# A change to a kernel

A Trainium2 kernel in Tile. Each change is traced through the code before it is run; then its result is given, and at the end why.

## The inputs

From the reference program:

~~~python
D_MODEL = 1024
BATCH = 1
SEQ = 256
DEPTH = 2
HEAD_DIM = 64
GROUP_WIDTH = D_MODEL // 2
GROUP_HEADS = GROUP_WIDTH // HEAD_DIM
RW_HEADS = GROUP_HEADS
RW_DIM = GROUP_WIDTH
DECAY_LORA = 64
AAA_LORA = 64
GATE_LORA = 128
RW_GN_EPS = 64e-5
MLA_HEADS = GROUP_HEADS
MLA_NOPE = HEAD_DIM
MLA_ROPE = HEAD_DIM // 2
MLA_V = HEAD_DIM
MLA_Q_RANK = D_MODEL // 4
MLA_KV_RANK = D_MODEL // 8
FOX_HEADS = GROUP_HEADS
FOX_DIM = GROUP_WIDTH
MOBA_HEADS = GROUP_HEADS
MOBA_DIM = GROUP_WIDTH
MOBA_BLOCK = 256
MOBA_TOPK = 3
MOBA_Q_CHUNK = 32
Q_BLOCK = 128
ROPE_THETA = 10000.0
NORM_EPS = 1e-6
D_FF = 256 * ((8 * D_MODEL // 3 + 255) // 256)
N_EXPERTS = 8
TOP_K = 2
D_EXPERT = 7 * D_MODEL // 2
RW_SIZES = (RW_DIM, RW_DIM, RW_DIM, DECAY_LORA, AAA_LORA, GATE_LORA)
RW_COLS = sum(RW_SIZES)
MLA_SIZES = (MLA_Q_RANK, MLA_KV_RANK, MLA_ROPE)
IN0_COLS = RW_COLS + sum(MLA_SIZES)
FOX_SIZES = (FOX_DIM, FOX_DIM, FOX_DIM, FOX_HEADS)
FOX_COLS = sum(FOX_SIZES)
def setup_inputs(seed: int = 0) -> dict:
    key = jax.random.key(seed)
    ks = iter(jax.random.split(key, 40))
    D = D_MODEL
    def nrm(shape, scale):
        return scale * jax.random.normal(next(ks), shape, jnp.float32)
    def gain(n):
        return 1.0 + nrm((n,), 0.05)
    return {
        'x': nrm((BATCH, SEQ, D), 1.0),
        'norm_mix_0': gain(D),
        'w_in_0': nrm((D, IN0_COLS), D ** -0.5),
        'shift_mu_0': jax.random.uniform(next(ks), (RW_COLS,), jnp.float32, 0.2, 0.8),
        'rw_w0_0': jax.random.uniform(next(ks), (RW_DIM,), jnp.float32, -6.0, -1.0),
        'rw_w2_0': nrm((DECAY_LORA, RW_DIM), DECAY_LORA ** -0.5),
        'rw_a0_0': nrm((RW_DIM,), 0.1),
        'rw_a2_0': nrm((AAA_LORA, RW_DIM), AAA_LORA ** -0.5),
        'rw_g2_0': nrm((GATE_LORA, RW_DIM), GATE_LORA ** -0.5),
        'rw_kk_0': 0.85 + nrm((RW_DIM,), 0.05),
        'rw_ka_0': 1.0 + nrm((RW_DIM,), 0.05),
        'rw_rk_0': nrm((RW_HEADS, HEAD_DIM), 0.1),
        'rw_lnx_g_0': gain(RW_DIM),
        'rw_lnx_b_0': nrm((RW_DIM,), 0.02),
        'mla_qnorm_0': gain(MLA_Q_RANK),
        'mla_wuq_0': nrm((MLA_Q_RANK, MLA_HEADS * (MLA_NOPE + MLA_ROPE)), MLA_Q_RANK ** -0.5),
        'mla_kvnorm_0': gain(MLA_KV_RANK),
        'mla_wukv_0': nrm((MLA_KV_RANK, MLA_HEADS * (MLA_NOPE + MLA_V)), MLA_KV_RANK ** -0.5),
        'w_out_0': nrm((MIX0_OUT, D), MIX0_OUT ** -0.5),
        'norm_ffn_0': gain(D),
        'ffn_wg_0': nrm((D, D_FF), D ** -0.5),
        'ffn_wu_0': nrm((D, D_FF), D ** -0.5),
        'ffn_wd_0': nrm((D_FF, D), D_FF ** -0.5),
        'norm_mix_1': gain(D),
        'w_in_1': nrm((D, IN1_COLS), D ** -0.5),
        'fox_bf_1': 3.0 + nrm((FOX_HEADS,), 0.5),
        'w_out_1': nrm((MIX1_OUT, D), MIX1_OUT ** -0.5),
        'norm_ffn_1': gain(D),
        'router_1': nrm((D, N_EXPERTS), D ** -0.5),
        'moe_wg_1': nrm((N_EXPERTS, D, D_EXPERT), D ** -0.5),
        'moe_wu_1': nrm((N_EXPERTS, D, D_EXPERT), D ** -0.5),
        'moe_wd_1': nrm((N_EXPERTS, D_EXPERT, D), D_EXPERT ** -0.5),
        'final_norm': gain(D),
    }
def setup_inputs(seed=0):
    import zlib
    import numpy as np
    out = dict(_drawn_inputs(seed))
    spreads = {}
    factors = {'rw_lnx_b_0': 4.024, 'mla_qnorm_0': 3.06}
    for name, (base, spread) in spreads.items():
        noise = np.random.default_rng([zlib.crc32(name.encode()), seed]).standard_normal(out[name].shape)
        drawn = base * np.exp(spread * noise) if base else spread * noise
        out[name] = __import__('jax').numpy.asarray(drawn.astype(out[name].dtype))
    for name, factor in factors.items():
        out[name] = (out[name] * factor).astype(out[name].dtype)
    return out
~~~

## The kernel

This version passes the check below. Parts that the changes do not touch are left out, as marked.

~~~python
import math
from contextlib import ExitStack, contextmanager
import numpy as np
import concourse.bass as bass
import concourse.tile as tile
from concourse import mybir
from concourse.bass import ds
F32 = mybir.dt.float32
F32R = mybir.dt.float32r
BF = mybir.dt.bfloat16
I32 = mybir.dt.int32
I16 = mybir.dt.int16
# ... lines 13 to 23 left out
DE = 3584
NFC = DE // 512
# ... lines 26 to 36 left out
def _consts():
# ... lines 38 to 40 left out
    same = p[:, None] // 64 == p[None, :] // 64
# ... lines 42 to 64 left out
    k = {"fold": np.concatenate([np.eye(64), np.eye(64)]).astype(f),
         "place": np.broadcast_to(np.array(PLACE, f), (128, 8)).copy(),
         "number": np.broadcast_to(e.astype(f), (128, 8)).copy()}
    return c, d, k, np.concatenate(msk, 1)
_CST, _CSL, _CSK, _MSK = _consts()
# ... lines 70 to 78 left out
_VOFF = {}
# ... lines 80 to 84 left out
def build(tc, I, out, dbg=None, upto=99):
    with ExitStack() as es:
        _build(tc, tc.nc, es, I, out, dbg or {}, upto)
def _build(tc, nc, es, I, out, dbg, upto):
    const = es.enter_context(tc.tile_pool(name="const", bufs=1))
# ... lines 90 to 94 left out
    def right(stack, name, bufs):
        return stack.enter_context(tc.tile_pool(name=name, bufs=bufs, side="right", reuse_waits="tile"))
# ... lines 97 to 106 left out
    def ps(shape, name, tag="ps"):
        return banks[tag].tile(shape, F32, name=name, tag=tag)
    @contextmanager
    def in_order(start=None):
        traced = nc.cur_bb.bb.instructions
        start = len(traced) if start is None else start
# ... lines 113 to 123 left out
    def load_pieces(src, n, piece, mid=None):
        raws = []
        for j in range(0, n, piece):
# ... lines 127 to 129 left out
            raws.append(raw[:, :w])
            if len(raws) == 2 and mid is not None:
# ... lines 132 to 138 left out
    def split_raw(raw):
# ... lines 140 to 142 left out
        split_to(hi[:, :w], lo[:, :w], raw)
        return hi[:, :w], lo[:, :w]
    def split_to(hi, lo, src):
        nc.scalar.copy(out=hi, in_=src)
        nc.vector.tensor_tensor(out=lo, in0=src, in1=hi.bitcast(F32), op=OP.subtract)
    def mm3(o, a, b, start, stop):
        nc.tensor.matmul(o, lhsT=a[0], rhs=b[0], start=start, stop=False)
        nc.tensor.matmul(o, lhsT=a[1], rhs=b[0], start=False, stop=False)
        nc.tensor.matmul(o, lhsT=a[0], rhs=b[1], start=False, stop=stop)
# ... lines 152 to 154 left out
    ident = const.tile([128, 128], F32, name="ident")
    csk = const.tile([128, NCSK], F32, name="csk")
    before = ExitStack()
# ... lines 158 to 161 left out
    def gain(k, n=D, t=None, o=0, eng=None):
        g = t if t is not None else b4([128, D], "gain")
# ... lines 164 to 178 left out
    def preload(func, after=None):
        after = eps if after is None else after.bitcast(F32)
        nc.scalar.activation(dummy, after, func, bias=eps, scale=0.0)
# ... lines 182 to 187 left out
    def late_consts(pool):
# ... lines 189 to 193 left out
        nc.gpsimd.tensor_copy(identb, ident)
# ... lines 195 to 198 left out
    class Blocks:
        def __init__(self, n, name, alloc):
            self.t = [(alloc([128, 4, S], name + "h", F32R), alloc([128, 4, S], name + "l", F32R))
                      for _ in range(-(-n // 4))]
# ... lines 203 to 210 left out
    half = (slice(0, 512), slice(512, 1024))
    def rsqrt(y, x, t):
        nc.vector.tensor_scalar(t.bitcast(I32), x.bitcast(I32), 1, None, op0=OP.logical_shift_right)
        nc.vector.tensor_scalar(y.bitcast(I32), t.bitcast(I32), -1.0, float(0x5F3759DF), op0=OP.mult, op1=OP.add)
        for _ in range(3):
# ... lines 216 to 218 left out
    def rstd(tb, junk, mid=None):
        ss = small.tile([128, 2], F32, name="ss", bufs=4)
        for q in range(2):
            o = junk[:, half[q % (junk.shape[-1] // 512)]]
            nc.scalar.activation(o, h[:, tb, half[q]], AF.Square, accum_out=ss[:, q:q + 1])
        if mid is not None:
# ... lines 225 to 228 left out
        if mid is None:
            nc.vector.reciprocal(rs, rs)
        return rs
    class Norm:
# ... lines 233 to 237 left out
        def scale(self, tb, q):
            c = half[q]
            nc.vector.scalar_tensor_tensor(self.t[tb][:, c], h[:, tb, c], self.rs, self.g[:, c],
                                           op0=OP.mult, op1=OP.mult)
        def transpose(self, tb, q, tag="ps"):
            pt = ps([128, 4, 128], "pt", tag)
            for k in range(4):
                kb = 4 * q + k
                nc.tensor.transpose(pt[:, k, :], self.t[tb][:, kb * 128:(kb + 1) * 128], ident)
            return pt
        def block(self, tb, q, tag="ps"):
            hi, lo = self.u.four(q, tok(tb))
            split_to(hi, lo, self.transpose(tb, q, tag))
    class First:
# ... lines 252 to 254 left out
        def split(self, i):
# ... lines 256 to 258 left out
            nc.scalar.copy(out=hi, in_=raw)
# ... lines 260 to 262 left out
        def run(self, N, sink, tag="ps", at=2):
            acc = [ps([128, self.n], "tp", tag) for _ in range(2)]
            for j, (i, tb) in enumerate(((0, 0), (1, 0), (2, 0), (0, 1), (1, 1), (2, 1), (3, 0), (3, 1))):
                if j == at:
                    for q in range(2):
                        N.block(1, q)
                if i not in self.w:
                    self.split(i)
                tok_step(acc, N.u, self.w[i], self.n, i, tb)
                if i == 3:
                    sink(tb, acc[tb])
    def ring_gain(k):
        return gain(k, t=wraw.tile([128, D], F32, name="raw", tag="raw"))
    def norm_tiles(stack, t=None):
        up = right(stack, "u", 4)
        if t is None:
            tp = right(stack, "un", 2)
            t = [tp.tile([128, D], F32, name="un") for _ in range(2)]
# ... lines 281 to 293 left out
    def last_down(dp, hook, N, first, ptag):
        hook.append(lambda: first and N.block(0, 0, ptag))
        for step in dp:
            if step == "tail":
# ... lines 298 to 300 left out
            if step == "first":
                break
# ... lines 303 to 308 left out
        run(dp)
# ... lines 310 to 317 left out
    def attention(att, qT, kT, vtok, scale, res, tags):
# ... lines 319 to 321 left out
        y = [b4([128, NH, 64], "yt") for _ in range(2)]
        for hh in range(NH):
# ... lines 324 to 334 left out
            nc.vector.tensor_reduce(mx[:, 0:1], sc[:, 0:128], axis=AX.X, op=OP.max)
            nc.vector.tensor_reduce(mx[:, 1:2], sc[:, 128:384], axis=AX.X, op=OP.max)
# ... lines 337 to 345 left out
            for b in range(3):
                nc.tensor.transpose(pt[:, b * 128:(b + 1) * 128], P[:, b * 128:(b + 1) * 128], ident)
            PT = att.tile([128, 384], F32, name="PTs")
            if j % 2:
                nc.scalar.copy(out=PT, in_=pt)
# ... lines 351 to 364 left out
        for tb in range(2):
            pt = ps([128, 4, 128], "pt", tP)
            yf = y[tb].rearrange("p h v -> p (h v)")
            for k in range(4):
                nc.tensor.transpose(pt[:, k, :], yf[:, k * 128:(k + 1) * 128], ident)
            hi, lo = y_.four(0, tok(tb))
            split_to(hi, lo, pt)
            yield
        res.append(y_)
    def down_proj(src, nk, y, func=None, tag="acc", hook=(), ahead=0):
# ... lines 375 to 380 left out
        acc = [[ps([128, 512], "acc", tag) for _ in range(2)] for _ in range(2)]
        steps = [(k, tb) for k in range(nk - tail) for tb in range(2)]
        steps += [(k, tb) for tb in range(2) for k in range(nk - tail, nk)]
        for k, tb in steps:
# ... lines 385 to 387 left out
            if k == nk - tail and tb == 0 and func is not None:
                preload(func, y(nk - 1)[0][:, 0:1])
            for q in range(2):
                c = half[q]
                mm3(acc[tb][q], a, (w[k][0][:, c], w[k][1][:, c]), k == 0, k == nk - 1)
# ... lines 393 to 400 left out
    def tok_step(acc, u, w, n, i, tb):
        for k in range(2):
            kb = 2 * i + k
            c = slice(k * n, (k + 1) * n)
            mm3(acc[tb], u(kb, tok(tb)), (w[0][:, c], w[1][:, c]), kb == 0, kb == 7)
    due = []
    def tok_proj(src, n, u, sink, tag="ps"):
        sp = stream(src, 8 * n, piece=2 * n)
        acc = [ps([128, n], "tp", tag) for _ in range(2)]
        w = {}
        for i, tb in ((0, 0), (1, 0), (0, 1), (1, 1), (2, 0), (2, 1), (3, 0), (3, 1)):
# ... lines 412 to 420 left out
    def col_proj(src, nb, m, u, sink):
        sp = stream(src, nb * 8 * m, piece=8 * m)
        for j in range(nb):
            wh, wl = sp(j)
            a = ps([m, S], "cp")
            for kb in range(8):
                s = slice(kb * m, (kb + 1) * m)
                mm3(a, (wh[:, s], wl[:, s]), u(kb), kb == 0, kb == 7)
            sink(j, a)
            yield
    def run(*gens):
        gens = list(gens)
        while gens:
            for g in list(gens):
                if next(g, "end") == "end":
                    gens.remove(g)
    def first_steps(gen, n):
        for _ in range(n):
            next(gen)
            yield
    def spread(gen, every, fill):
        for n, _ in enumerate(gen):
            if n % every == every - 1:
                next(fill, None)
        run(fill)
    def chain(*gens):
        for g in gens:
            yield from g
    def rope(alloc, dst, src, tab, d, tb, nh):
        co = tab[:, tb, None, 0:d].to_broadcast([128, nh, d])
        a, b = (alloc("rope", nh * d).rearrange("p (h d) -> p h d", d=d) for _ in range(2))
        hd = d // 2
        nc.vector.tensor_tensor(out=a, in0=src, in1=co, op=OP.mult)
        nc.vector.tensor_tensor(out=b[:, :, 0:hd], in0=src[:, :, hd:d],
                                in1=tab[:, tb, None, d:d + hd].to_broadcast([128, nh, hd]), op=OP.mult)
        nc.vector.tensor_tensor(out=b[:, :, hd:d], in0=src[:, :, 0:hd],
                                in1=tab[:, tb, None, d + hd:2 * d].to_broadcast([128, nh, hd]), op=OP.mult)
        nc.vector.tensor_tensor(out=dst, in0=a, in1=b, op=OP.add)
    with ExitStack() as l0:
        set_banks(l0, ps=4, pp0=2, pp1=2)
# ... lines 461 to 473 left out
        nc.sync.dma_start(ident, I["ident"])
# ... lines 475 to 477 left out
        N = Norm(g0, [b4([128, D], "un") for _ in range(2)], b4)
# ... lines 479 to 490 left out
        mo = _VOFF["mu"][0]
        nc.vector.tensor_scalar(omu, vec[:, mo:mo + 14], -1.0, 1.0, op0=OP.mult, op1=OP.add)
# ... lines 493 to 506 left out
        sg, aa, gg, Pt, iP, kn, bb, k2, sq = ({} for _ in range(9))
# ... lines 508 to 535 left out
        def decay(b):
            L = b1("L")
# ... lines 538 to 544 left out
        def keys(bs):
            a = ps([128, 2, 2, 2], "nn")
            for i, b in enumerate(bs):
# ... lines 548 to 556 left out
            for tb in range(2):
                nc.tensor.transpose(t[:, tok(tb)], rn[:, tb].rearrange("p a b -> p (a b)"), ident)
            rT = b1("rT")
            nc.scalar.copy(out=rT[0:4], in_=t)
            yield
            for i, b in enumerate(bs):
# ... lines 563 to 573 left out
        Y, bonus, mv = {}, {}, {}
# ... lines 575 to 580 left out
        def pair(p):
# ... lines 582 to 587 left out
            bd = [blockdiag("bdx", bufs=6)[:, 0] for _ in range(3)]
# ... lines 589 to 594 left out
            for s in halves:
                nc.scalar.copy(out=bV[s, :, s], in_=c4(v[s]))
                for w in range(2):
                    nc.scalar.copy(out=bCR[s, w, :, s], in_=KR[s, :, w, :])
            G = [rt.tile([128, 2, 4, 128], F32, name=f"G{w}") for w in range(2)]
            for w, lh in enumerate((bB, bK)):
# ... lines 601 to 611 left out
            nc.gpsimd.tensor_copy(U, ident[:, None, :].to_broadcast([128, 4, 128]))
# ... lines 613 to 620 left out
            X = rt.tile([128, 4, 128], F32, name="X")
            nc.gpsimd.memset(X, 0.0)
# ... lines 623 to 626 left out
            for w, lh in enumerate((bB, bK, bV)):
                g = ps([128, 4, 128], "tk", pp)
                for c in range(4):
                    nc.tensor.transpose(g[:, c, :], lh[:, c, :], ident)
                if w < 2:
                    nc.scalar.copy(out=tk[w], in_=g)
                else:
                    for s in halves:
                        nc.scalar.copy(out=vs[s], in_=g[s, :, s])
            yield
            for lv in range(1, 6):
# ... lines 638 to 641 left out
                g = ps([128, 4, 128], "X", pp)
                for c in range(4):
                    nc.tensor.matmul(g[:, c, :], lhsT=An[:, c, :], rhs=T[:, c, :], start=True, stop=True)
                nc.scalar.copy(out=part(X, lv, 0), in_=part(g, lv, 0))
                yield
                g = ps([128, 4, 128], "dU", pp)
                for c in range(4):
                    nc.tensor.matmul(g[:, c, :], lhsT=X[:, c, :], rhs=U[:, c, :], start=True, stop=True)
# ... lines 650 to 658 left out
            Y[p] = b1("Y")
            mv[p] = rt.tile([128, 4, 2], F32, name="mv")
            Sp = None
            for c in range(4):
# ... lines 663 to 667 left out
                nc.scalar.copy(out=W, in_=w_)
# ... lines 669 to 686 left out
                y_ = ps([128, 64], "Y", pp)
# ... lines 688 to 691 left out
                nc.scalar.copy(out=c4(Y[p])[:, c, :], in_=y_)
                bn = rt.tile([128, 6], F32, name="bn")
                nc.vector.bn_stats(bn, c4(Y[p])[:, c, :])
# ... lines 695 to 699 left out
        def finish(p, table=False):
            if not ya:
                ya.append(Blocks(4, "ya", b4))
            Yc = c4(Y[p])
# ... lines 704 to 718 left out
            for c in range(4):
                nc.tensor.transpose(g[:, c, :], bd[:, c, :], ident)
# ... lines 721 to 727 left out
            split_to(hi, lo, y_)
# ... lines 729 to 733 left out
        def lat_sink(tb, acc):
# ... lines 735 to 743 left out
            nc.scalar.copy(out=kr[:, tb, :], in_=acc[:, 384:416])
        def lat_T():
            for tb in range(2):
                pt = ps([128, 3, 128], "pt")
                for k in range(3):
                    nc.tensor.transpose(pt[:, k, :], lat[tb][:, k * 128:(k + 1) * 128], ident)
                split_to(lat_[0][:, :, tok(tb)], lat_[1][:, :, tok(tb)], pt)
                yield
        def mla():
# ... lines 753 to 756 left out
            def heads_T(w, src):
                for g in range(2):
                    t = qkT[w, g] = b4([128, 4, S], "qkT")
                    for hp in range(2):
                        pt = ps([96, 2, 2, 128], "qkT")
                        for hh in range(2):
                            for tb in range(2):
                                nc.tensor.transpose(pt[:, hh, tb, :], src[tb][:, 4 * g + 2 * hp + hh, :], ident)
                        (nc.scalar.copy if hp % 2 else nc.vector.tensor_copy)(
# ... lines 766 to 769 left out
            q_ = [b4([128, NH, 96], "qtok") for _ in range(2)]
            for tb in range(2):
                qf = q_[tb].rearrange("p h d -> p (h d)")
                for o, n in ((0, 512), (512, 256)):
                    a = ps([128, n], "mq")
                    for k in range(2):
                        mm3(a, lt(k, tb), (uq[k][0][:, o:o + n], uq[k][1][:, o:o + n]), k == 0, k == 1)
                    nc.scalar.copy(out=qf[:, o:o + n], in_=a)
                rope(b1, q_[tb][:, :, 64:96], q_[tb][:, :, 64:96], tab, 32, tb, NH)
                yield
            yield from heads_T(0, q_)
            ukh, ukl = stream(I["mla_w"][:, 1536:2560], 1024)(0)
            k_ = [b4([128, NH, 96], "ktok") for _ in range(2)]
            vt = b4([128, 2, NH, 64], "vtok")
            for tb in range(2):
                for g in range(2):
                    a = ps([128, 4, 128], "mk")
                    s = slice(g * 512, (g + 1) * 512)
                    mm3(a.rearrange("p h d -> p (h d)"), lt(2, tb), (ukh[:, s], ukl[:, s]), True, True)
                    nc.scalar.copy(out=k_[tb][:, 4 * g:4 * g + 4, 0:64], in_=a[:, :, 0:64])
# ... lines 790 to 794 left out
            yield from heads_T(1, k_)
            yield from attention(att, lambda hh, tb: qkT[0, hh // 4][0:96, hh % 4, tok(tb)],
# ... lines 797 to 800 left out
        with in_order(mark):
            first.run(N, lat_sink, at=3)
        late_consts(rt)
        proj = col_proj(w0s[:, 0:14336], 14, 128, u, rw_sink)
        for _ in range(4):
            next(proj)
        gates()
        next(proj)
# ... lines 809 to 811 left out
        for _ in range(3):
            next(proj)
            next(ky)
        def more():
            next(proj)
            yield
            next(proj)
# ... lines 819 to 822 left out
            for _ in range(3):
                next(proj)
                next(ky)
                yield
            out_gates()
            yield from proj
        def lockstep(pairs, *fills):
            pairs = list(pairs)
            n = 0
            while pairs:
                for g in list(pairs):
                    if next(g, "end") == "end":
                        pairs.remove(g)
                for fill, start in fills:
                    if n >= start:
                        next(fill, None)
# ... lines 839 to 851 left out
        end = [finish(2, True), finish(3, True)]
        with in_order(mark):
            for step in "ffoooofofofofo":
                if step == "o":
                    next(out_, None)
                else:
                    next(end[0], None)
                    end.reverse()
# ... lines 860 to 865 left out
        N = Norm(ring_gain("norm_ffn_0"), *norm_tiles(u0))
        first, _ = last_down(out_, hook, N, (I["ffn_gu"][:, 0:4096], 512), "pp1")
# ... lines 868 to 870 left out
    with ExitStack() as l0:
        set_banks(l0, ps=4, acc=4)
# ... lines 873 to 876 left out
        held = {}
        def gu_tok_sink(i):
            def sink(tb, acc):
# ... lines 880 to 885 left out
                pt = ps([128, 4, 128], "pt")
                for k in range(4):
                    nc.tensor.transpose(pt[:, k, :], hm[:, k * 128:(k + 1) * 128], ident)
                hi, lo = hid.four(0, tok(tb))
                split_to(hi, lo, pt)
            return sink
        def gu_sink(j, acc):
# ... lines 893 to 900 left out
            split_to(hi, lo, hm)
        with in_order(mark):
            first.run(N, gu_tok_sink(0), "acc")
        run(tok_proj(I["ffn_gu"][:, 4096:8192], 512, u, gu_tok_sink(1), "acc"))
        run(col_proj(I["ffn_gu"][:, 8192:], 2 * (NFB - 4), 128, u, gu_sink))
        u0.close()
        wraw0 = right(es, "wraw0", NRAW0)
# ... lines 908 to 914 left out
        N = Norm(ring_gain("norm_mix_1"), *norm_tiles(l1, [t[:, tb] for tb in range(2)]))
# ... lines 916 to 928 left out
    with l1:
        mp = right(l1, "fox", 1)
        set_banks(psl1, ps=4, S=2, P=1, O=1)
# ... lines 932 to 946 left out
        fz = [b4([NH, 4, S], "fz") for _ in range(2)]
# ... lines 948 to 968 left out
        def q_sink(j, acc):
            nc.scalar.copy(out=qz[0][0:64, 2 * j, :], in_=acc[0:64])
            nc.scalar.copy(out=qz[0][64:128, 2 * j + 1, :], in_=acc[64:128])
# ... lines 972 to 974 left out
        def v_sink(i):
            def sink(tb, acc):
                nc.scalar.copy(out=vts[i][:, tb].rearrange("p h v -> p (h v)"), in_=acc)
# ... lines 978 to 983 left out
        def qk_sink(w):
            def sink(tb, acc):
# ... lines 986 to 989 left out
                def turned():
                    pt = ps([128, 4, 128], "pt")
                    for k in range(4):
                        nc.tensor.transpose(pt[:, k, :], rf[:, k * 128:(k + 1) * 128], ident)
                    t = tok(tb)
                    if w:
                        nc.scalar.copy(out=kT[:, :, t], in_=pt)
                    else:
                        zz = qz[1].rearrange("p (j i) s -> p j i s", i=2)
                        nc.scalar.copy(out=zz[0:64, :, 0, t], in_=pt[0:64])
                        nc.scalar.copy(out=zz[64:128, :, 1, t], in_=pt[64:128])
                due.append(turned)
            return sink
        ring = [wraw0] * NRAW0
        def load(src, eng=None):
            p = ring.pop(0)
            ring.append(p)
            if p is wraw:
                return stream(src, 2048)
            raw = a8([128, 2048], "mraw") if p is a8p else p.tile([128, 2048], F32, name="mraw", tag="mraw")
# ... lines 1010 to 1012 left out
        def load_early():
            early.append(load(I["moe"][0, 0, len(early)]))
        yc, yd = [], []
        with in_order(mark):
            first.run(N, v_sink(0))
        load_early()
        load_early()
        run(col_proj(w1s[:, 0:64], 1, 8, u, f_sink))
        run(col_proj(w1s[:, 64:4160], 4, 128, u, q_sink))
        load_early()
        run(col_proj(w1s[:, 4160:8256], 4, 128, u, k_sink))
# ... lines 1024 to 1036 left out
    N = Norm(ring_gain("norm_ffn_1"), [t[:, tb] for tb in range(2)])
    for kb in range(8):
        nc.gpsimd.tensor_scalar(rw[:, kb, :], rw[:, kb, :], V("nf", kb), None, op0=OP.mult)
# ... lines 1040 to 1058 left out
    def turn(tb, q, copy):
        pt = ps([128, 4, 128], "pt", "S")
        for k in range(4):
            nc.tensor.transpose(pt[:, k, :], h[:, tb, (4 * q + k) * 128:(4 * q + k + 1) * 128], ident)
        copy(out=tT[:, tb, 4 * q:4 * q + 4], in_=pt)
    def logits(tb, ks):
        for kb in ks:
            nc.tensor.matmul(lg[tb][:, 0, :], lhsT=tT[:, tb, kb, :], rhs=rw[:, kb, :], start=kb == 0, stop=kb == 7)
    def gained(tb):
        for c in half:
            nc.gpsimd.tensor_tensor(out=N.t[tb][:, c], in0=h[:, tb, c], in1=N.g[:, c], op=OP.mult)
    def scaled(tb):
        for c in half:
# ... lines 1072 to 1074 left out
    def top2(tb, between=None):
# ... lines 1076 to 1082 left out
        if between is not None:
# ... lines 1084 to 1089 left out
    def slots1():
# ... lines 1091 to 1096 left out
        set_banks(es, ps=3, gu=2, hT=1, Y=2)
# ... lines 1098 to 1106 left out
    def gates():
        nc.vector.tensor_reduce(gm[:, :, 0], L, axis=AX.X, op=OP.max)
        nc.vector.tensor_tensor(out=comb, in0=L, in1=gm[:, :, 0:1].to_broadcast([128, 2, NE]), op=OP.subtract)
        for tb in range(2):
            nc.scalar.activation(comb[:, tb], comb[:, tb], AF.Exp, scale=scales[tb])
        yield
        preload(AF.Silu, comb[:, 0, 0:1])
        nc.vector.tensor_tensor(out=comb, in0=comb, in1=mb, op=OP.mult)
        nc.vector.tensor_reduce(gm[:, :, 1], comb, axis=AX.X, op=OP.add)
        nc.vector.reciprocal(gm[:, :, 1], gm[:, :, 1])
        nc.vector.tensor_tensor(out=comb, in0=comb, in1=gm[:, :, 1:2].to_broadcast([128, 2, NE]), op=OP.mult)
        yield
        yield from turns()
    def sq8(ap):
        return ap.rearrange("p (i j) -> p i j", i=NE)
    def turns():
        nc.vector.tensor_copy(first_, cnt)
        nc.vector.tensor_scalar(first_[:, 0:1], cnt[:, 0:1], 1024.0, None, op0=OP.add)
        t = mt.tile([128, 256], F32, name="sel", bufs=1)
        cmp_ = t[:, 0:128].rearrange("p (w i j) -> p w i j", w=2, i=NE)
        turn_of = sq8(t[:, 128:192])
        lower(sq8(t[:, 192:256]))
        cj, ci = first_[:, None, :].to_broadcast([128, NE, NE]), first_[:, :, None].to_broadcast([128, NE, NE])
        nc.vector.tensor_tensor(out=cmp_[:, 0], in0=cj, in1=ci, op=OP.is_gt)
        nc.vector.tensor_tensor(out=cmp_[:, 1], in0=cj, in1=ci, op=OP.is_equal)
        yield
        nc.vector.tensor_tensor(out=cmp_[:, 1], in0=cmp_[:, 1], in1=sq8(t[:, 192:256]), op=OP.mult)
        nc.vector.tensor_reduce(place, cmp_.rearrange("p w i j -> p i w j"), axis=AX.XY, op=OP.add)
        nc.vector.tensor_tensor(out=turn_of, in0=place[:, None, :].to_broadcast([128, NE, NE]),
                                in1=C("place")[:, :, None].to_broadcast([128, NE, NE]), op=OP.is_equal)
        yield
        nc.vector.tensor_tensor(out=cmp_[:, 0], in0=turn_of, in1=C("number")[:, None, :].to_broadcast([128, NE, NE]), op=OP.mult)
        nc.vector.tensor_reduce(which, cmp_[:, 0], axis=AX.X, op=OP.add)
        nc.vector.tensor_copy(idx, which)
        yield
        for dst, src in ((rank_t, rank), (comb_t, comb)):
            nc.vector.tensor_tensor(out=cmp_, in0=turn_of[:, None].to_broadcast([128, 2, NE, NE]),
                                    in1=src[:, :, None, :].to_broadcast([128, 2, NE, NE]), op=OP.mult)
            nc.vector.tensor_reduce(dst, cmp_, axis=AX.X, op=OP.add)
            yield
        nc.vector.tensor_scalar(room, place, NLARGE - 0.5, 64.0, op0=OP.is_lt, op1=OP.mult)
        nc.vector.tensor_scalar(room, room, 64.0, None, op0=OP.add)
        nc.vector.tensor_tensor(out=first_, in0=cnt, in1=room, op=OP.subtract)
        nc.vector.tensor_reduce(overi, first_, axis=AX.X, op=OP.max)
        for s in range(1, NE):
            turn_reg[s] = nc.values_load(idx[0:1, s:s + 1], engines=[mybir.EngineType.SP], min_val=0, max_val=NE - 1,
                                         skip_runtime_bounds_check_because="one-hot sum of 0 to 7")
        yield
    turn_reg = {}
    gf = [None]
    def experts(kinds, late=None, hook=None):
        X, SEL = {}, {}
        side = [iter(())]
        last = len(kinds) - 1
        deferred = []
        def after(n, f):
            deferred.append([n, f])
        def tick():
            for d in list(deferred):
                d[0] -= 1
                if d[0] == 0:
                    deferred.remove(d)
                    d[1]()
        def weights(e, fc, j):
            if late is None or e == 0:
                return I["moe"][e, fc, j]
            return I["moe"][ds(turn_reg[e], 1), fc, j].rearrange("o p n -> (o p) n")
        def col(e, w):
            t = (rank, comb) if late is None or e == 0 else (rank_t, comb_t)
            return lambda tb: t[w][:, tb, e:e + 1]
        def dispatch(e, late=None):
            large = kinds[e] == "L"
            sel = mt.tile([128, 2, 128], F32, name="sel", bufs=1)
            rk = col(e, 0)
            def pick(tb):
                if large:
                    nc.vector.tensor_scalar(sel[:, tb, :], iota, rk(tb), None, op0=OP.is_equal)
                else:
                    nc.vector.tensor_scalar(sel[:, tb, :].rearrange("p (a b) -> p a b", a=2),
                                            iota[:, None, 0:64].to_broadcast([128, 2, 64]), rk(tb), None,
                                            op0=OP.is_equal)
            def gather(q, k, tb):
                c = slice((4 * q + k) * 128, (4 * q + k + 1) * 128)
# ... lines 1190 to 1202 stand in the diff
                        nc.tensor.matmul(pt[:, kb, :], lhsT=N.t[tb][:, kb * 128:(kb + 1) * 128], rhs=sel[:, tb, 0:64],
# ... lines 1204 to 1211 stand in the diff
                    for q in range(2):
                        pts[q] = ps([128, 4, 128], "xT")
                        for k in range(4):
                            gather(q, k, 0)
                            if (q, k) == (1, 1):
                                next(late)
                    pick(1)
                    next(late, None)
# ... lines 1220 to 1240 stand in the diff
                if fc + 1 < NFC:
                    units += [(e, fc + 1, j) for j in range(4)]
                elif e < last:
                    units += [(e + 1, 0, j) for j in range(4)]
                units += [(e, fc, j) for j in (4, 5)]
        raws, ready = [(sp, i) for sp in early for i in range(2)], []
        del units[:len(early)], early[:]
        def load_unit(eng=None):
            sp = load(weights(*units.pop(0)), eng)
            raws.extend((sp, i) for i in range(2))
        def run_ahead(n=1 + AHEAD):
            while len(ready) < n and (raws or units):
                if not raws:
                    load_unit()
                    if not units:
                        gf[0] = gain("final_norm", t=wraw.tile([128, D], F32, name="raw", tag="raw"), eng=nc.sync)
                sp, i = raws.pop(0)
                ready.append(sp(i))
# ... lines 1259 to 1267 stand in the diff
            sums = {}
            for w in range(2):
# ... lines 1270 to 1288 stand in the diff
            sgt = mt.tile([128, 512], F32, name="msg", bufs=1)
            nc.scalar.activation(sgt, acc[0], AF.Silu)
            if end:
                preload(AF.Sqrt)
            nc.vector.tensor_tensor(out=sgt, in0=sgt, in1=acc[1], op=OP.mult)
            return sgt
        def fold(sums, end):
            H = mt.tile([128, 4, 128], F32R, name="mhh")
            t = mt.tile([128, 512], F32, name="mhl").rearrange("p (w f t) -> p w f t", w=2, f=4)
            pt = []
            def turned():
                pt.append(ps([128, 2, 4, 64], "hT", "hT"))
                for w in range(2):
                    for f in range(4):
                        nc.tensor.matmul(pt[0][:, w, f, :], lhsT=sums[w][:, f * 128:(f + 1) * 128], rhs=C("fold"),
                                         start=True, stop=True)
            def silu():
# ... lines 1306 to 1315 stand in the diff
            for f in range(4):
                nc.tensor.transpose(pt[:, f, :], sgt[:, f * 128:(f + 1) * 128], ident)
            hi = mt.tile([128, 4, 128], F32R, name="mhh")
            lo = mt.tile([128, 4, 128], F32R, name="mhl")
            split_to(hi, lo, pt)
            return hi, lo
        def down(e, fc, hd, Y, nx, every=0):
            large = kinds[e] == "L"
            turn = nx is not None and kinds[e if fc + 1 < NFC else e + 1] == "L"
            for f in range(4):
# ... lines 1326 to 1350 stand in the diff
                for q in range(2):
                    c = half[q]
                    a = ps([128, 512], "cmb")
                    nc.tensor.matmul(a, lhsT=sT[:, tb, :], rhs=yh[:, c], start=True, stop=False)
                    nc.tensor.matmul(a, lhsT=sT[:, tb, :], rhs=yl[:, c], start=False, stop=True)
                    nc.vector.scalar_tensor_tensor(h[:, tb, c], a, cb(tb), h[:, tb, c], op0=OP.mult, op1=OP.add)
                    for _ in range(3):
                        yield
        if late is not None:
            for _ in range(NRAW2):
                load_unit()
            load_unit(nc.gpsimd)
            for n in range(PRE):
                run_ahead(n + 1)
                yield
# ... lines 1366 to 1371 stand in the diff
            hd = hidden_T(hd)
        side[0] = turned()
        for e in range(len(kinds)):
            Y = [ps([128, 512], "Y", "Y") for _ in range(2)]
            for fc in range(NFC):
                if fc + 1 < NFC:
                    nx = gate_up(e, fc + 1)
                elif e < last:
# ... lines 1380 to 1398 stand in the diff
    last = 99
    for n, step in enumerate(out_):
        if step == "tail":
            mark = len(nc.cur_bb.bb.instructions)
        if step == "first":
            gained(0)
            scales[0] = rstd(0, junk)
            last = n
        if n == last + 1 and PRE:
            next(moe)
        if step is None and n == last + 2:
            for q in range(2):
                turn(0, q, nc.scalar.copy)
    gained(1)
    if PRE > 1:
        next(moe)
    def keep_warm(n):
        t = ps([128, 512], "warm", "ps")
        for _ in range(n):
            nc.tensor.matmul(t, lhsT=onesb, rhs=onesb[:, None, :].to_broadcast([128, 4, 128]), start=True, stop=True)
    logits(0, range(4))
    keep_warm(1)
    turn(1, 0, nc.scalar.copy)
    turn(1, 1, nc.vector.tensor_copy)
    keep_warm(1)
    logits(0, range(4, 8))
    top2(0)
    lg[1] = ps([128, 1, NE], "lg", "S")
    logits(1, range(6))
    nc.tensor.matmul(lg[0][:, 1, :], lhsT=trib, rhs=mb[:, 0], start=True, stop=True)
    logits(1, range(6, 8))
    slots(0, lg[0][:, 1])
    l1l.close()
    before.close()
    mt = left(es, "moet", 2)
    mo = left(es, "moe", 1)
    wraw3 = left(es, "wraw3", NRAW3)
    ring[:0] = [wraw] * (NWRAW // 2) + [a8p] + [wraw3] * NRAW3
    dump("h3", h)
    if upto <= 3:
        return
    if upto <= 4:
        return
    ov = out.rearrange("(t p) d -> p t d", p=128)
    def final():
        ot = [wraw.tile([128, D], F32, name="raw", tag="raw") for _ in range(2)]
        for tb in range(2):
            r = small.tile([128, 1], F32, name="rf", bufs=4)
            nc.scalar.activation(ot[tb], h[:, tb], AF.Square, accum_out=r)
            nc.scalar.activation(r, r, AF.Sqrt, bias=eps, scale=1.0 / D)
            nc.vector.reciprocal(r, r)
            for q in range(2):
                c = half[q]
                nc.vector.scalar_tensor_tensor(ot[tb][:, c], h[:, tb, c], r, gf[0][:, c], op0=OP.mult, op1=OP.mult)
                nc.sync.dma_start(ov[:, tb, c], ot[tb][:, c])
    with in_order(mark):
        run(moe)
        final()
    rv = nc.values_load(overi[0:1, 0:1])
    with tc.If(rv > 0):
        for tb in range(2):
            nc.vector.tensor_tensor(out=rank[:, tb], in0=rank[:, tb], in1=room, op=OP.subtract)
        run(experts("L" * NE))
        final()
    with tc.If(rv > 128):
        nc.vector.tensor_scalar(rank, rank, -128.0, None, op0=OP.add)
        run(experts("L" * NE))
        final()
def _cols(w, m=128):
    k, n = w.shape
    return w.reshape(k // 128, 128, n // m, m).transpose(1, 2, 0, 3).reshape(128, -1)
def _rows(w):
    k, n = w.shape
    return w.reshape(k // 128, 128, n).transpose(1, 0, 2).reshape(128, -1)
def layout(a):
    a = {k: np.asarray(v) for k, v in a.items()}
    f = np.float32
    w = a["w_in_0"]
    rk = [w[:, i * 512:(i + 1) * 512] for i in range(3)]
    blk = [w[:, 1536:1664], w[:, 1664:1792]]
    for i, b in ((1, 0), (1, 1), (0, 0), (2, 0), (0, 1), (2, 1), (1, 2), (1, 3), (0, 2), (2, 2), (0, 3), (2, 3)):
        blk.append(rk[i][:, b * 128:(b + 1) * 128])
# ... lines 1481 to 1501 left out
    moe = np.empty((NE, NFC, 6, 128, 2048), f)
    for i, n in enumerate(("moe_wg_1", "moe_wu_1")):
        v = a[n].reshape(NE, 2, 4, 128, NFC, 512).transpose(0, 4, 1, 3, 2, 5)
        moe[:, :, 2 * i:2 * i + 2] = v.reshape(NE, NFC, 2, 128, 2048)
    v = a["moe_wd_1"].reshape(NE, NFC, 2, 2, 128, D).transpose(0, 1, 2, 4, 3, 5)
    moe[:, :, 4:6] = v.reshape(NE, NFC, 2, 128, 2048)
    r = dict(x=a["x"].reshape(S, D), vec=vec, w_in_0=w_in_0, lora=lora,
# ... lines 1509 to 1512 left out
             ident=np.eye(128, dtype=f), cmask=_MSK, norm_mix_0=a["norm_mix_0"], norm_ffn_0=a["norm_ffn_0"], norm_mix_1=a["norm_mix_1"],
# ... lines 1514 to 1516 left out
def kernel(**inputs):
    import concourse.bacc as bacc
    from concourse.bass_utils import run_bass_kernel_spmd
    arrays = layout(inputs)
    nc = bacc.Bacc("TRN2", target_bir_lowering=False, num_devices=1)
    I = {k: nc.dram_tensor(f"in_{k}", v.shape, mybir.dt.from_np(v.dtype), kind="ExternalInput").ap()
# ... lines 1523 to 1528 left out
~~~

## The check

Each version is built for the chip and then run in the instruction-level simulator with its race detector on. The run must end, and the outputs must be finite and agree with the reference within bounds. A version can fail by a data race, a semaphore race, a deadlock, NaN or inf, wrong values, a read of memory that it has not written, or a refusal by the build. The simulator fills memory that was never written with NaN and refuses most reads of bytes that still belong to an earlier tile. Tile gives a tile its slot at its first write; tiles of one tag take their slots in the order in which the code first writes them, while other ready work may be reordered; a deadlock over slots is found when the kernel is built. The race detector takes semaphore waits and drains, with what follows from them, as order. Queue order serves between TensorE's matmuls and transposes, except in the row-tile case below; on another engine it does not order a compute instruction's write after an earlier compute instruction's read, whatever the distance. It also counts as data races, when nothing orders them, two engines on one PSUM bank and 32-partition quadrant, reads included; two matmuls from different row tiles of one tiling mode into one bank and quadrant; and two Pool instructions in which different Q7 cores both read or both write the same 16 partitions, the cores being counted from each operand's start partition. A wait on an engine's compute instruction covers its earlier compute instructions. Most reads of SBUF or PSUM bytes last written under another tensor's name are refused, padding included.

## Change 1, to the kernel above

~~~diff
--- before.py
+++ after.py
@@ -1190,13 +1190,23 @@
                 nc.tensor.matmul(pts[q][:, k, :], lhsT=N.t[tb][:, c], rhs=sel[:, tb, :],
                                  start=tb == 0 and (k == 0 or late is None), stop=tb == 1 and (k == 3 or late is None))
             pts = {}
+            def parts(q):
+                if q == 0:
+                    X[e] = mo.tile([128, 2, 8, 128], F32R, name="x")
+                split_to(X[e][:, 0, 4 * q:4 * q + 4], X[e][:, 1, 4 * q:4 * q + 4], pts[q])
+            def turned():
+                pt = ps([128, 2, 128], "selT")
+                for tb in range(2):
+                    nc.tensor.transpose(pt[:, tb, :], sel[:, tb, :], ident)
+                yield
+                sT = SEL[e] = mt.tile([128, 2, 128], F32R, name="sT")
+                nc.scalar.copy(out=sT, in_=pt)
+                yield
             pick(0)
             if late is None:
                 pick(1)
             yield
-            x = X[e] = mo.tile([128, 2, 8, 128], F32R, name="x")
             if not large:
-                X[e] = x[:, 0]
                 pt = ps([128, 8, 64], "xT")
                 for kb in range(8):
                     for tb in range(2):
@@ -1204,8 +1214,12 @@
                                          start=tb == 0, stop=tb == 1)
                     if kb % 2:
                         yield
-                split_to(x[:, 0, :, 0:64], x[:, 0, :, 64:128], pt)
-                yield
+                yield from turned()
+                yield "parts"
+                for _ in range(2):
+                    yield
+                X[e] = mo.tile([128, 2, 8, 128], F32R, name="x")[:, 0]
+                split_to(X[e][:, :, 0:64], X[e][:, :, 64:128], pt)
             else:
                 if late is not None:
                     next(late)
@@ -1220,21 +1234,20 @@
                 for q in range(2):
                     if late is None:
                         pts[q] = ps([128, 4, 128], "xT")
-                    pt = pts[q]
                     for k in range(4):
                         if late is None:
                             gather(q, k, 0)
                         gather(q, k, 1)
-                        if k == 1:
+                        if k % 2:
                             yield
-                    split_to(x[:, 0, 4 * q:4 * q + 4], x[:, 1, 4 * q:4 * q + 4], pt)
-                    yield
-            pt = ps([128, 2, 128], "selT")
-            for tb in range(2):
-                nc.tensor.transpose(pt[:, tb, :], sel[:, tb, :], ident)
-            sT = SEL[e] = mt.tile([128, 2, 128], F32R, name="sT")
-            nc.scalar.copy(out=sT, in_=pt)
-            yield
+                    if late is not None:
+                        parts(q)
+                yield from turned()
+                if late is None:
+                    yield "parts"
+                    for q in range(2):
+                        yield
+                        parts(q)
         units = [(0, 0, j) for j in range(4)]
         for e in range(len(kinds)):
             for fc in range(NFC):
@@ -1259,9 +1272,12 @@
         def piece():
             run_ahead()
             return ready.pop(0)
-        def mm2(o, a, b, start, stop):
-            nc.tensor.matmul(o, lhsT=a, rhs=b[0], start=start, stop=False)
-            nc.tensor.matmul(o, lhsT=a, rhs=b[1], start=False, stop=stop)
+        def products(large, terms):
+            for o, a, b, start, stop in terms:
+                for i, x in enumerate(a if large else (a,)):
+                    nc.tensor.matmul(o, lhsT=x, rhs=b[0], start=start and i == 0, stop=False)
+            for o, a, b, start, stop in terms:
+                nc.tensor.matmul(o, lhsT=a[0] if large else a, rhs=b[1], start=False, stop=stop)
         def gate_up(e, fc):
             large = kinds[e] == "L"
             acc = []
@@ -1270,19 +1286,19 @@
                 a = ps([128, 512], "gu", "gu")
                 for i in range(4):
                     wh, wl = piece()
+                    terms = []
                     for k in range(2):
                         kb = 2 * i + k
                         c = slice(k * 512, (k + 1) * 512)
-                        if large:
-                            mm3(a, (X[e][:, 0, kb, :], X[e][:, 1, kb, :]), (wh[:, c], wl[:, c]), kb == 0, kb == 7)
-                        else:
-                            mm2(a, X[e][:, kb, :], (wh[:, c], wl[:, c]), kb == 0, kb == 7)
+                        x = (X[e][:, 0, kb, :], X[e][:, 1, kb, :]) if large else X[e][:, kb, :]
+                        terms.append((a, x, (wh[:, c], wl[:, c]), kb == 0, kb == 7))
+                    products(large, terms)
                     tick()
                     next(side[0], None)
                 acc.append(a)
                 if not large:
                     t = sums[w] = mt.tile([128, 512], F32, name=("msg", "mhl")[w], **({} if w else {"bufs": 1}))
-                    after(1, lambda t=t, a=a: nc.scalar.copy(out=t, in_=a))
+                    after(1 if (e, fc) == (last, NFC - 1) else 3, lambda t=t, a=a: nc.scalar.copy(out=t, in_=a))
             end = (e, fc) == (last, NFC - 1)
             if not large:
                 return fold(sums, end)
@@ -1306,10 +1322,12 @@
                 nc.scalar.activation(t[:, 0], pt[0][:, 0], AF.Silu)
                 if end:
                     preload(AF.Sqrt)
+            def times():
                 nc.vector.tensor_tensor(out=t[:, 1], in0=t[:, 0], in1=pt[0][:, 1], op=OP.mult)
-            after(2, turned)
-            after(3, silu)
-            after(4, lambda: split_to(H[:, :, 0:64], H[:, :, 64:128], t[:, 1]))
+            def parts():
+                split_to(H[:, :, 0:64], H[:, :, 64:128], t[:, 1])
+            for n, f in zip((2, 3, 3, 4) if end else (4, 8, 8, 11), (turned, silu, times, parts)):
+                after(n, f)
             return H
         def hidden_T(sgt):
             pt = ps([128, 4, 128], "hT", "hT")
@@ -1326,25 +1344,21 @@
                 wh, wl = piece()
                 if turn and f == (3 if (e, fc) != (last, NFC - 2) else 2):
                     nx = hidden_T(nx)
-                for q in range(2):
-                    c = half[q]
-                    start, stop = fc == 0 and f == 0, fc == NFC - 1 and f == 3
-                    if large:
-                        mm3(Y[q], (hd[0][:, f, :], hd[1][:, f, :]), (wh[:, c], wl[:, c]), start, stop)
-                    else:
-                        mm2(Y[q], hd[:, f, :], (wh[:, c], wl[:, c]), start, stop)
-                    if every:
-                        next(side[0], None)
+                x = (hd[0][:, f, :], hd[1][:, f, :]) if large else hd[:, f, :]
+                products(large, [(Y[q], x, (wh[:, half[q]], wl[:, half[q]]), fc == 0 and f == 0, fc == NFC - 1 and f == 3)
+                                 for q in range(2)])
+                for _ in range(every):
+                    next(side[0], None)
                 tick()
             return nx
-        def combine(e, Y):
+        def combine(e, Y, wait):
             yh, yl = mo.tile([128, D], F32R, name="yh"), mo.tile([128, D], F32R, name="yl")
             for q in range(2):
+                for _ in range(wait if q == 0 else 2):
+                    yield
                 c = half[q]
                 split_to(yh[:, c], yl[:, c], Y[q])
-                yield
-                if q == 0:
-                    yield
+            yield
             sT = SEL[e]
             cb = col(e, 1)
             for tb in range(2):
@@ -1366,6 +1380,11 @@
         run(dispatch(0, late))
         run_ahead()
         hd = gate_up(0, 0)
+        def until_parts(steps):
+            for step in steps:
+                if step == "parts":
+                    return
+                yield
         def turned():
             nonlocal hd
             yield
@@ -1380,19 +1399,20 @@
                     nx = gate_up(e + 1, 0)
                 else:
                     nx = None
-                swap = fc == NFC - 2 and e < last
-                if swap:
+                if fc == NFC - 3 and e < last:
+                    nxt = dispatch(e + 1)
+                    side[0] = until_parts(nxt)
+                    hd = down(e, fc, hd, Y, nx, 2)
+                    run(side[0])
+                elif fc == NFC - 2 and e < last:
                     side[0] = nxt
-                hd = down(e, fc, hd, Y, nx, swap)
-                if swap:
-                    run(side[0])
-                if fc == 3 and e < last:
-                    nxt = dispatch(e + 1)
-                    next(nxt)
+                    hd = down(e, fc, hd, Y, nx, 1)
+                    run(nxt)
+                else:
+                    hd = down(e, fc, hd, Y, nx)
                 if (e, fc) == (0, 1) and hook is not None:
                     side[0] = hook()
-            side[0] = combine(e, Y)
-            next(side[0])
+            side[0] = combine(e, Y, 3 if e < last else 0)
         run(side[0])
     ring[:0] = [wraw2] * NRAW2 + [a8p]
     moe = experts(KIND, slots1(), gates)
~~~

### Trace

1. The diff, in order.
- `dispatch` gains `parts(q)` (X tile, tag x, `mo`, bufs=1) and `turned()` (selT in tag ps, sT in `mt`).
- The small branch builds selT/sT, yields `"parts"`, then splits `pt` into X. The large branch does the same, except under `late`.
- `mm2` and the inner `mm3` calls become `products`, which reorders matmuls on the gu and Y banks.
- The copies of gu to msg/mhl move from 1 tick to 3.
- The fold delays (2,3,4) become (4,8,8,11), or (2,3,3,4) at the end.
- `down` advances the side generator `every` times per f.
- `combine` gains `wait`. The main loop starts dispatch at fc 4 and its parts at fc 5.

2. `products` in the large case. For i=0 the terms are kb=0,1 on one bank: a0·wh(kb0) with start, a1·wh(kb0), a0·wh(kb1), a1·wh(kb1), then a0·wl(kb0), a0·wl(kb1). Is there a second start in the bank? `start and i == 0` is true only for kb 0, so there is one. At i=3 the stop falls on kb 7, the last matmul written. The set of products equals `mm3`'s. In `down` the two terms are Y[0] and Y[1], each its own bank with its own start at fc=0, f=0. For small kinds `(a,)` holds one [hi|lo] operand, multiplied by wh and then wl, as `mm2` did. The sums agree.

3. Generator control. `until_parts(nxt)` returns when it sees `"parts"`; does that close `nxt`? The main loop still holds the name `nxt`, so it stays suspended. At fc=4 `down(..., 2)` makes 4·2=8 advances and `run(side[0])` drains the rest. A small dispatch has 1+4+2=7 yields before `"parts"`, a large one 1+4+2=7 as well. At fc=5 `side[0] = nxt`; four advances, then `run(nxt)` on a finished generator ends at once. For `run(dispatch(0, None))` in the fallback, the string `"parts"` is not `"end"`, so the run continues.

4. Is unfinished side work dropped at fc=4? `combine(e-1)` with wait 3 needs 3 yields, 2 yields, 1, then 4·3=12: 18 yields. `gate_up(e,1)`, `(e,2)` and `(e,3)` offer 24 advances, before fc=4. The hook is set after fc=1 of e=0; `gates` has 2 yields and `turns` 6. `gate_up(0,3)` alone gives 8 advances, and `(0,4)` and `(0,5)` follow. So `rank_t`, `comb_t` and the `sel` tile of `turns` are finished before `dispatch(1)` picks into tag sel (bufs=1).

5. X has one slot. X[e+1] is first written at fc=5 during `down(e,5)`. The last reader of X[e] is `gate_up(e, 6)`, written earlier in that same iteration. During that `gate_up`, `side[0]` is the exhausted `until_parts`, so nothing writes X[e+1] early. First reads of X[e+1] are in `gate_up(e+1,0)` at fc=6, after `run(nxt)`. The small split fills `[:, :, 0:64]` and `64:128` of all eight kb, exactly what `X[e][:, kb, :]` reads. With `late`, `parts(q)` runs right after each q, and `parts(0)` creates the tile before `parts(1)`.

6. PSUM tag ps has 3 banks. A large dispatch holds pts[0] and pts[1] from fc=4 to fc=5, and selT takes the third. Could another ps tile be written in between? `gate_up(e,6)` uses gu, `fold` and `hidden_T` use hT, `down` uses Y, and the cmb tiles of `combine(e-1)` ended by fc=2. So three is enough. At `combine(e)` the pts have been read.

7. The gathers: with late None each k opens its own start, closed at tb=1 before the next k. Start clears bits and leaves data, as the Trainium skill's PSUM page states, so the finished k slices survive until the delayed split.

8. Y has 2 banks, and `combine` now waits. Advances in `gate_up(e+1,1)`: 1, 2, 3 are empty, 4 splits Y[0], 5 is empty, 6 splits Y[1], 7 starts cmb. All are within 8 and before `down(e+1,0)` writes the new Y tiles. No slot cycle arises. With wait 0 for the last expert, `run(side[0])` finishes it.

9. The ticks. Steady order is gate_up(n+1), down(n), gate_up(n+2), down(n+1): 4+8=12 ticks lie between the fold of n+1 and its first read. Sum1 is copied at tick 3, `turned` runs at 4, `silu` and `times` at 8 in list order, `parts` at 11. Since 11 is below 12, `hd` is written before `down(n+1)` reads it.
- Sum0 was registered after 4 ticks of gate_up and fires on that gate_up's tick 7, so it too is written before `turned`.

10. Tiles under these delays.
- gu (2 banks): a0 is copied at gate_up tick 7, a1 at down tick 3. The next gate_up starts after down tick 4.
- msg (1 slot): sum0(n+1) is read at tick 4; sum0(n+2) is first written at tick 11.
- mhl (2 slots): sum1 lives over ticks 3 to 4, t over 8 to 11.
- hT (1 bank): written at 4, last read at 8, next written at 16.
- mhh (2 slots): H(n+1) is written at 11, after down(n)'s reads of H(n).

11. Kind changes, as `KIND` is unseen. L to S: lo(e,6) is still live in mhl during down(e,6) while sum1(e+1,0) is written at tick 3: two slots, two tiles. t comes at tick 8, after down(e,6). sgt was read by `hidden_T` in down(e,5), before sum0 takes msg. S to L: all fold actions of (e,6) end by tick 11, before `hidden_T` in down(e,6) takes hT and mhl; sgt takes msg after `turned` at tick 4. Both directions have their slots.

12. The end case: fold(last,6) has down(last,5), 4 ticks. Sum1 at 1 precedes `turned` at 2, then silu, times at 3, `parts` at 4, then down(last,6). Fold (last,5) reached 11 in gate_up(last,6), so hT and mhl are clear. Sum0 uses delay 1 and is written on tick 5 of that gate_up.

13. sT has 2 slots: SEL[e+1] is written at fc=4, when SEL[e-1] is done and only SEL[e] is live. `sel` is fully picked before `turned` transposes it. Operand kinds are unchanged: matmul into PSUM, ACT copy and DVE with a single PSUM input.

14. Weighing: no fault was found. The riskiest new access is `down(n+1)` reading H written at tick 11 of 12, together with the ps banks held across fc 4 to 5. It is closed by the (4, 8, 8, 11) tuple against 4+8 ticks, and by gu, hT and Y being separate tags. Unseen lines of the `late` path leave a small risk. The forecast is that the version passes.

Verdict before the run: it passes the check (chance of passing: 88 in 100).

### Result

The version passed the check. It also gave the right result on a Trainium2 chip.

## Why change 1 passed

A near version deadlocked:

~~~text
DeadlockException: Deadlock detected!
Tile x_6945 (needed by I-6946, InstTensorCopy from kernel.py::146) is waiting for a slot of tag 'x' (without tag= or offset=, a tile's tag is its name) of pool 'moe' (bufs=1); all of that tag's slots are held by x_6032.
Tile mraw_7346 (needed by I-7347, InstDMACopy from kernel.py::1010) is waiting for a slot of tag 'mraw' (without tag= or offset=, a tile's tag is its name) of pool 'wraw0' (bufs=4); all of that tag's slots are held by mraw_6949, mraw_6971, mraw_6994, mraw_7328.
If the tiles on a line above must be live at the same time, raise bufs= for their tag or give some of them another tag.
  line 1542, in kernel: with tile.TileContext(nc) as tc:
~~~

From that version to this one:

~~~diff
--- before.py
+++ after.py
@@ -1381,4 +1381,9 @@
         run_ahead()
         hd = gate_up(0, 0)
+        def until_parts(steps):
+            for step in steps:
+                if step == "parts":
+                    return
+                yield
         def turned():
             nonlocal hd
@@ -1396,10 +1401,8 @@
                     nx = None
                 if fc == NFC - 3 and e < last:
-                    side[0] = nxt = dispatch(e + 1)
+                    nxt = dispatch(e + 1)
+                    side[0] = until_parts(nxt)
                     hd = down(e, fc, hd, Y, nx, 2)
-                    for step in nxt:
-                        if step == "parts":
-                            break
-                    side[0] = iter(())
+                    run(side[0])
                 elif fc == NFC - 2 and e < last:
                     side[0] = nxt
~~~

The easiest place to break is the stop at `"parts"`. `down(e, fc, hd, Y, nx, 2)` advances `side[0]` 4·2 = 8 times. On the path without `late`, a small or large dispatch yields 1+4+2 = 7 times and then yields `"parts"`, so the eighth advance takes the marker.

In the near version `side[0]` was `nxt` itself. The marker was swallowed inside `down`, and `for step in nxt:` then found none and ran on through the writes of X[e+1]. Those came before `gate_up(e, 6)`, which still reads X[e]. `mo` gives tag x one slot. The message fits: `x_6945` waits for the slot held by `x_6032`. The stalled weight load `mraw_7346` is likely the knock-on, its four slots held by weights whose readers stand behind the blocked write.

Here `until_parts` itself sees the marker and returns. Later `next(side[0], None)` calls, and `run(side[0])`, do nothing. `nxt` stays suspended until `side[0] = nxt` at fc = NFC - 2, after `gate_up(e, 6)` is written. Three of the four advances there finish it.

The deciding rule comes from the message and the stated slot rule: one slot cannot pass to a new tile written before the old tile's last reader when that reader stands behind the blocked write. The near version gave no program; this one passed in the simulator and, separately, gave the right result on the chip.

The trace in hindsight. Steps 3 and 5 decided it: `until_parts` stops at the marker, and X[e+1] is written only after the last read of X[e]. Step 3 has both counts, 8 advances and 7 yields, but does not draw the consequence that the eighth advance takes `"parts"`, so its `run(side[0])` has nothing left to drain. Step 14 names H and the ps banks as the riskiest, whereas the near version broke at the x slot. Step 11 checks both changes of kind because `KIND` is unseen, and step 14 leaves the unseen `late` lines open; the passing run settles both for the kinds used.

To carry over. When a generator is paused at a marker and other code advances it a fixed number of times, count the yields before the marker against those advances, and check who receives the marker. If it can be swallowed, check whether the code behind it first writes a one-slot tile whose old holder still has reads to come.
